# A change to a kernel

A Trainium2 kernel in Tile. Each change is traced through the code before it is run; then its result is given, and at the end why.

## The inputs

From the reference program:

~~~python
D_MODEL = 1024
BATCH = 1
SEQ = 1024
DEPTH = 1
GRID_W = 64
N_HEADS = 8
N_KV_HEADS = 2
HEAD_DIM = 64
ROPE_THETA = 10000.0
Q_BLOCK = 128
SSD_D_INNER = 1024
SSD_HEAD_DIM = 64
SSD_N_HEADS = SSD_D_INNER // SSD_HEAD_DIM
SSD_GROUPS = 2
SSD_HEADS_PER_GROUP = SSD_N_HEADS // SSD_GROUPS
SSD_D_STATE = 128
SSD_CONV_W = 5
SSD_CHUNK = 128
PEER_HEADS = 8
PEER_N_KEYS = 128
PEER_N_EXPERTS = PEER_N_KEYS * PEER_N_KEYS
PEER_D_QUERY = 256
PEER_D_HALF = PEER_D_QUERY // 2
PEER_TOPK = 16
PEER_TOKEN_BLOCK = 128
N_BRANCH = 2
EPS = 1e-6
ATT_Q_W = N_HEADS * HEAD_DIM
ATT_KV_W = N_KV_HEADS * HEAD_DIM
SSD_XBC_W = SSD_D_INNER + 2 * SSD_GROUPS * SSD_D_STATE
GATE_W = N_BRANCH * D_MODEL
IN_W = ATT_Q_W + 2 * ATT_KV_W + SSD_D_INNER + SSD_XBC_W + 2 * SSD_N_HEADS + GATE_W
kernel_name = 'hybrid_gqa_ssd_peer_encoder_block'
~~~

The reference program's inputs, by name, type and shape:

~~~text
x: float32 [1, 1024, 1024]
c: float32 [1, 1024]
ada_w: float32 [1, 1024, 6144]
ada_b: float32 [1, 6144]
norm1_w: float32 [1, 1024]
w_in: float32 [1, 1024, 5408]
q_gain: float32 [1, 64]
k_gain: float32 [1, 64]
conv_w: float32 [1, 5, 1536]
conv_b: float32 [1, 1536]
dt_bias_f: float32 [1, 16]
dt_bias_b: float32 [1, 16]
a_log_f: float32 [1, 16]
a_log_b: float32 [1, 16]
d_skip: float32 [1, 16]
ssd_norm_w: float32 [1, 1024]
w_attn_up: float32 [1, 512, 1024]
w_ssd_up: float32 [1, 1024, 1024]
w_out: float32 [1, 1024, 1024]
norm2_w: float32 [1, 1024]
peer_w_query: float32 [1, 1024, 2048]
peer_keys1: float32 [1, 8, 128, 128]
peer_keys2: float32 [1, 8, 128, 128]
peer_u: float32 [1, 16384, 1024]
peer_v: float32 [1, 16384, 1024]
final_norm_w: float32 [1024]
~~~

## The kernel

This version passes the check below. Parts that the changes do not touch are left out, as marked.

~~~python
from contextlib import ExitStack
import numpy as np
import concourse.bass as bass
import concourse.tile as tile
from concourse import mybir
from concourse._compat import with_exitstack
F32 = mybir.dt.float32
FR = mybir.dt.float32r
BF = mybir.dt.bfloat16
I32 = mybir.dt.int32
U32 = mybir.dt.uint32
AF = mybir.ActivationFunctionType
OP = mybir.AluOpType
AX = mybir.AxisListType
PSUM = bass.MemoryType.PSUM
D = 1024
S = 1024
NB = 2
NT = S // 128
TB = NB * 128
TA = S - TB
CUTS = [(0, TB), (TB, TA // 2), (TB + TA // 2, TA // 2)]
EPS = 1e-6
NEG = -3.0e38
EG = 3
NPARK = 52
BSTEP = 3
FSTEP = 2
NROW = 5
GTB = 1
GB = 6
RATE = 0.33
VB = 3
M0 = 2
TBLK = 64
C_ADAB, C_N1, C_N2, C_FN, C_SN, C_CW, C_CB, C_DS, C_QG, C_KG = 0, 48, 56, 64, 72, 80, 140, 152, 160, 161
N_COLS = 162
K_ID, K_SEL, K_ONE, N_KA = 0, 128, 640, 768
K_BSEL, K_HSEL, K_QSEL, K_U, K_L, K_GT, K_LT, N_KB = 0, 32, 1056, 1568, 1696, 1824, 1952, 2080
K_IO, K_I50, N_KR = 0, 128, 178
PARKED = [c for c in range(128) if (c + 1) * NPARK // 128 > c * NPARK // 128]
PAIRS = [(a, b) for a in range(16) for b in range(16) if (a + 1) * (b + 1) <= 16]
LENS = [16 // (a + 1) for a in range(16)]
STARTS = [sum(LENS[:a]) for a in range(16)]
NCAND = len(PAIRS)
def constants():
# ... lines 47 to 51 left out
    ka[:, K_ONE:K_ONE + 128] = 1.0
    kb = np.zeros((128, N_KB), np.float32)
    kb[p, K_BSEL + p // 64] = 1.0
    for j in range(8):
        for s in range(2):
            kb[2 * j + s, K_HSEL + 128 * j + 64 * s:K_HSEL + 128 * j + 64 * s + 64] = 1.0
    for i in range(4):
        for s in range(2):
            kb[32 * i + s, K_QSEL + 128 * i + 64 * s:K_QSEL + 128 * i + 64 * s + 64] = 1.0
    kb[:, K_U:K_U + 128] = p[:, None] <= p[None, :]
    kb[:, K_L:K_L + 128] = p[:, None] >= p[None, :]
    kb[:, K_GT:K_GT + 128] = p[:, None] > p[None, :]
    kb[:, K_LT:K_LT + 128] = p[:, None] < p[None, :]
    kr = np.zeros((128, N_KR), np.float32)
    kr[:, K_IO:K_IO + 128] = p[None, :]
    kr[:, K_I50:K_I50 + NCAND] = np.arange(NCAND)[None, :]
    return {"ka": ka, "kb": kb, "kr": kr}
def rope_tables():
    inv = (np.float32(10000.0) ** (-np.arange(0, 32, 2, dtype=np.float32) / np.float32(32))).astype(np.float32)
    t = np.arange(S)
    row, col = (t // 64).astype(np.float32), (t % 64).astype(np.float32)
    tab = np.zeros((2, 128, S), np.float32)
    for p in range(128):
        d = p % 64
        ang = (row if d < 32 else col) * inv[d % 16]
        tab[0, p] = np.cos(ang)
        tab[1, p] = np.sin(ang) * (-1.0 if d % 32 < 16 else 1.0)
    return tab
@with_exitstack
def block(ctx, tc, A, out, dbg=None):
    nc = tc.nc
    dbg = dbg or {}
    V, ACT, PE, POOL = nc.vector, nc.scalar, nc.tensor, nc.gpsimd
    def dump(name, i, ap):
        if name in dbg:
            nc.sync.dma_start(dbg[name][i], ap)
    def pool(name, side="left", space=None):
        kw = {"space": space} if space is not None else {"side": side}
        return tc.alloc_tile_pool(name=name, bufs=1, reuse_waits="tile", **kw)
    dram = ctx.enter_context(tc.tile_pool(name="dram", bufs=1, space=bass.MemoryType.DRAM))
    const = ctx.enter_context(tc.tile_pool(name="const", bufs=1))
    ka = const.tile([128, N_KA], F32, name="ka")
    nc.sync.dma_start(ka, A["ka"])
    cols = const.tile([128, N_COLS], F32, name="cols")
    nc.sync.dma_start(cols, A["cols"])
    rows = const.tile([128, 64], F32, name="rows")
    nc.sync.dma_start(rows, A["rows"].to_broadcast([128, 64]))
    mod = const.tile([128, 48], F32, name="mod")
    A1 = const.tile([128, 8], F32, name="A1")
    A2 = const.tile([128, 8], F32, name="A2")
    ident = ka[:, K_ID:K_ID + 128]
    one = ka[:, K_ONE:K_ONE + 128]
    def scratch(shape, name):
        return dram.tile(shape, F32, name=name)
    z_d = scratch([128, 8, S], "z_d")
    g_d = scratch([16, 128, S], "g_d")
    xs_d = scratch([128, 12, S], "xs_d")
    sb_d = scratch([7, 128, D], "sb_d")
# ... lines 110 to 114 left out
    def f32(t):
        return t.bitcast(F32)
    def v2(ap):
        return ap.rearrange("p (s w) -> p s w", s=2)
    def split(src, hi, lo, eng=None):
        ACT.copy(hi, src)
        (eng or POOL).tensor_tensor(lo, src, f32(hi), op=OP.subtract)
    wp = pool("wp")
    def weights(src, kd):
        raw = wp.tile([128, 8, 128], F32, name="wr", bufs=2)
        nc.sync.dma_start(raw[:, :kd], src)
        hi = wp.tile([128, 8, 128], FR, name="wh", bufs=2)
        lo = wp.tile([128, 8, 128], FR, name="wl", bufs=2)
        split(raw[:, :kd], hi[:, :kd], lo[:, :kd])
        return hi, lo
    kbp = pool("kbp")
    kb = kbp.tile([128, N_KB], F32, name="kb")
    mU, mL = kb[:, K_U:K_U + 128], kb[:, K_L:K_L + 128]
    mGT, mLT = kb[:, K_GT:K_GT + 128], kb[:, K_LT:K_LT + 128]
    mr = kbp.tile([128, 2, 128], FR, name="mr")
    def mm3(o, w, x, first, last):
        (wh, wl), (xh, xl) = w, x
        PE.matmul(o, lhsT=wh, rhs=xh, start=first, stop=False)
        PE.matmul(o, lhsT=wh, rhs=xl, start=False, stop=False)
        PE.matmul(o, lhsT=wl, rhs=xh, start=False, stop=last)
    def sums(sq, acc, n, first, last, sel=None):
        q = n // 4
        for i in range(4):
            PE.matmul(acc[32 * i:32 * i + 32, :q], lhsT=one[:, 0:32] if sel is None else sel,
                      rhs=sq[:, i * q:(i + 1) * q], start=first, stop=last)
    def rstd(p, acc, n, scale):
        q = n // 4
        t, r, w = (p.tile([128, q], F32, name=f"rstd{i}_{q}") for i in range(3))
        V.tensor_scalar(t, acc[:, :q], scale, EPS, op0=OP.mult, op1=OP.add)
        ACT.activation(r, t, AF.Sqrt)
        V.reciprocal(r, r)
        for _ in range(2):
            V.tensor_tensor(w, r, r, op=OP.mult)
            V.scalar_tensor_tensor(w, w, -0.5, t, op0=OP.mult, op1=OP.mult)
            V.scalar_tensor_tensor(r, w, 1.5, r, op0=OP.add, op1=OP.mult)
        return r
    def rbcast(o, rs, n, sel=None):
        q = n // 4
        w = min(n, 512)
        for i in range(4):
            s, at = divmod(i * q, w)
            dst = o[:, s, at:at + q] if n > 512 else o[:, at:at + q]
            PE.matmul(dst, lhsT=(ka[:, K_SEL + 128 * i:K_SEL + 128 * (i + 1)] if sel is None else sel[:, 128 * i:128 * (i + 1)]),
                      rhs=rs, start=True, stop=True, skip_group_check=True)
        return o if n > 512 else o[:, :n]
    psA = pool("psA", space=PSUM)
    def P2():
        return psA.tile([128, 2, 512], F32, name="pa", bufs=3)
    def P1():
        return psA.tile([128, 512], F32, name="pb", bufs=2)
    hp = pool("hp", "right")
    hh = hp.tile([128, 8, S], FR, name="hh")
    hl = hp.tile([128, 8, S], FR, name="hl")
    adap = pool("adap")
    cs = adap.tile([128, D], F32, name="cs")
    p0 = pool("p0")
    xt = p0.tile([128, 8, S], F32, name="xt")
    for m in range(8):
        nc.sync.dma_start(xt[:, m], A["xT"][:, m])
    nc.sync.dma_start(cs, A["cv"].to_broadcast([128, D]))
    ACT.activation(cs, cs, AF.Silu)
    def ada(i0, i1):
        for i in range(i0, i1):
            at = adap.tile([128, D], F32, name="at", bufs=3)
            nc.sync.dma_start(at, A["adaT"][i])
            V.scalar_tensor_tensor(at, at, 1.0, cs, op0=OP.mult, op1=OP.mult, accum_out=mod[:, i:i + 1])
        V.tensor_add(mod[:, i0:i1], mod[:, i0:i1], cols[:, C_ADAB + i0:C_ADAB + i1])
    acc = P1()
    for m in range(8):
        sq = p0.tile([128, S], F32, name="sq", bufs=2)
        ACT.activation(sq, xt[:, m], AF.Square)
        sums(sq, acc, S, m == 0, m == 7)
    ada(0, 16)
    nc.sync.dma_start(kb, A["kb"])
    V.scalar_tensor_tensor(A1, mod[:, 8:16], 1.0, cols[:, C_N1:C_N1 + 8], op0=OP.add, op1=OP.mult)
    rb = rbcast(P2(), rstd(p0, acc, S, 1.0 / D), S)
    for m in range(8):
        t = p0.tile([128, S], F32, name="ht", bufs=2)
        V.scalar_tensor_tensor(v2(t), v2(xt[:, m]), A1[:, m:m + 1], rb, op0=OP.mult, op1=OP.mult)
        ACT.activation(hh[:, m], t, AF.Identity, bias=mod[:, m:m + 1], scale=1.0)
        V.scalar_tensor_tensor(hl[:, m], t, mod[:, m:m + 1], f32(hh)[:, m], op0=OP.add, op1=OP.subtract)
    p0.release()
    def w_in(m, dest):
        wh, wl = weights(A["wi"][m], 8)
        for j in range(2):
            o = dest(j)
            for kd in range(8):
                js = slice(j * 512, (j + 1) * 512)
                mm3(o, (wh[:, kd], wl[:, kd]), (hh[:, kd, js], hl[:, kd, js]), kd == 0, kd == 7)
            yield j, o
    pq = pool("pq", "right")
    qs = [pq.tile([128, S], FR, name=f"qs{h}") for h in range(8)]
    kh = [pq.tile([128, S], FR, name=f"kh{h}") for h in range(2)]
    kl = [pq.tile([128, S], FR, name=f"kl{h}") for h in range(2)]
    vs = pq.tile([128, 8, 2, 2, 64], FR, name="vs")
    pr = pool("pr")
    cos = pr.tile([128, S], F32, name="cos")
    sin = pr.tile([128, S], F32, name="sin")
    nc.sync.dma_start(cos, A["rope"][0])
    nc.sync.dma_start(sin, A["rope"][1])
    def raw_tile(m):
        raw = pr.tile([128, S], F32, name="raw", bufs=2)
        o = P2()
        for j, oj in w_in(m, lambda j: o[:, j]):
            ACT.copy(raw[:, j * 512:(j + 1) * 512], oj)
        return raw
    for m in (4, 0, 1, 2, 3, 5):
        raw = raw_tile(m)
        if m == 5:
            o = P2()
            for b in range(8):
                PE.transpose(o[:, b // 4, (b % 4) * 128:(b % 4 + 1) * 128], raw[:, b * 128:(b + 1) * 128], ident)
            ov = o.rearrange("p s (b k d) -> p (s b) k d", b=4, k=2)
            ACT.copy(vs[:, :, :, 0, :], ov)
            V.tensor_tensor(vs[:, :, :, 1, :], ov, f32(vs)[:, :, :, 0, :], op=OP.subtract)
            continue
        sq = pr.tile([128, S], F32, name="sq")
        ACT.activation(sq, raw, AF.Square)
        acc = P1()
        sums(sq, acc, S, True, True, kb[:, K_BSEL:K_BSEL + 32])
        rb = rbcast(P2(), rstd(pr, acc, S, 1.0 / 64), S, kb[:, K_QSEL:K_QSEL + 512])
        g = cols[:, C_KG:C_KG + 1] if m == 4 else cols[:, C_QG:C_QG + 1]
        V.scalar_tensor_tensor(v2(raw), v2(raw), g, rb, op0=OP.mult, op1=OP.mult)
        sw = pr.tile([128, S], F32, name="sw")
        V.stream_shuffle(sw, raw, list(range(16, 32)) + list(range(16)))
        POOL.tensor_tensor(raw, raw, cos, op=OP.mult)
        V.tensor_tensor(sw, sw, sin, op=OP.mult)
        V.tensor_tensor(raw, raw, sw, op=OP.add)
        dump("qk", m, raw)
        a, b = raw[0:64], raw[64:128]
        if m < 4:
            e, f = qs[2 * m], qs[2 * m + 1]
            ACT.copy(e[0:64], a)
            V.tensor_tensor(e[64:128], a, f32(e)[0:64], op=OP.subtract)
            ACT.copy(f[64:128], b)
            V.tensor_tensor(f[0:64], b, f32(f)[64:128], op=OP.subtract)
        else:
            for g, src in ((0, a), (1, b)):
                own = f32(kh[g])[g * 64:g * 64 + 64]
                for s in range(2):
                    ACT.copy(kh[g][s * 64:s * 64 + 64], src)
                for s in range(2):
                    V.tensor_tensor(kl[g][s * 64:s * 64 + 64], src, own, op=OP.subtract)
    ada(16, 48)
    V.scalar_tensor_tensor(A2, mod[:, 32:40], 1.0, cols[:, C_N2:C_N2 + 8], op0=OP.add, op1=OP.mult)
    dump("mod", slice(None), mod)
    pr.release()
    adap.release()
    psA.release()
    psB = pool("psB", space=PSUM)
    pt = pool("pt", "right")
    drp = pool("drp")
    dr = drp.tile([32, S], F32, name="dr")
    pc = pool("pc")
    def conv_tiles():
        for m in (8, 9, 10, 11, 12, 0, 1, 2, 3, 4, 5, 6, 7):
            if m == 12:
                for j, o in w_in(18, lambda j: psB.tile([128, 512], F32, name="w", bufs=1)):
                    ACT.copy(dr[:, j * 512:(j + 1) * 512], o[0:32])
                yield
                continue
            pad = pc.tile([128, S + 4], F32, name="pad")
            POOL.memset(pad[:, 0:2], 0.0)
            POOL.memset(pad[:, S + 2:S + 4], 0.0)
            for j, o in w_in(6 + m, lambda j: psB.tile([128, 512], F32, name="w", bufs=1)):
                ACT.copy(pad[:, 2 + j * 512:2 + (j + 1) * 512], o)
            cv = pc.tile([128, S], F32, name="cv", bufs=2)
            for k in range(5):
                w = cols[:, C_CW + 5 * m + k:C_CW + 5 * m + k + 1]
                if k == 0:
                    V.tensor_scalar(cv, pad[:, 0:S], w, None, op0=OP.mult)
                else:
                    V.scalar_tensor_tensor(cv, pad[:, k:k + S], w, cv, op0=OP.mult, op1=OP.add)
            ACT.activation(cv, cv, AF.Silu, bias=cols[:, C_CB + m:C_CB + m + 1], scale=1.0)
            nc.sync.dma_start(xs_d[:, m], cv)
            yield
    def attention(g, qb):
        P = []
        for r in range(4):
            h = 4 * g + r
            o = psB.tile([128, 2, 512], F32, name="s", bufs=2)
            for j in range(2):
                for i, kk in enumerate((kh[g], kl[g])):
                    PE.matmul(o[:, j], lhsT=qs[h][:, qb * 128:(qb + 1) * 128], rhs=kk[:, j * 512:(j + 1) * 512],
                              start=(i == 0), stop=(i == 1))
            st = pt.tile([128, 4], F32, name="st", bufs=6)
            V.tensor_reduce(st[:, 0:1], o, axis=AX.XY, op=OP.max)
            V.tensor_scalar(st[:, 1:2], st[:, 0:1], -0.125, None, op0=OP.mult)
            p = pt.tile([128, S], F32, name="p", bufs=5)
            ACT.activation(v2(p), o, AF.Exp, bias=st[:, 1:2], scale=0.125, accum_out=st[:, 2:3])
            V.reciprocal(st[:, 3:4], st[:, 2:3])
            V.tensor_scalar(p, p, st[:, 3:4], None, op0=OP.mult)
            P.append(p)
        oo = psB.tile([128, 512], F32, name="oo")
        for sb in range(8):
            tp = psB.tile([128, 512], F32, name="tp", bufs=2)
            for r in range(4):
                PE.transpose(tp[:, r * 128:(r + 1) * 128], P[r][:, sb * 128:(sb + 1) * 128], ident)
            th = pt.tile([128, 512], FR, name="th", bufs=2)
            tl = pt.tile([128, 512], FR, name="tl", bufs=2)
            split(tp, th, tl, V)
            w = vs[:, sb, g].rearrange("p a d -> p (a d)")
            PE.matmul(oo, lhsT=w, rhs=th, start=(sb == 0), stop=False)
            PE.matmul(oo, lhsT=w, rhs=tl, start=False, stop=(sb == 7))
        low = pt.tile([64, 512], F32, name="low")
        ACT.copy(low, oo[64:128, :])
        at = pt.tile([128, 2, 128], F32, name="at", bufs=2)
        for s in range(2):
            V.tensor_tensor(at[s * 64:s * 64 + 64], oo.rearrange("p (m s q) -> p s m q", m=2, s=2)[0:64, s],
                            low.rearrange("p (m s q) -> p s m q", m=2, s=2)[:, s], op=OP.add)
        nc.sync.dma_start(att_d[:, 2 * g:2 * g + 2, qb * 128:(qb + 1) * 128], at)
    conv = conv_tiles()
    for g in range(2):
        for qb in range(8):
            attention(g, qb)
            next(conv, None)
    for _ in conv:
        pass
    dump("att", slice(None), att_d)
    pc.release()
    pt.release()
    pq.release()
    psB.release()
    psC = pool("psC", space=PSUM)
    def C2():
        return psC.tile([128, 2, 512], F32, name="pa", bufs=2)
    def C1():
        return psC.tile([128, 512], F32, name="pb", bufs=3)
    dtp = pool("dtp")
    av = dtp.tile([128, 8, 32], F32, name="av")
    avh = dtp.tile([128, 8, 32], FR, name="avh")
    avl = dtp.tile([128, 8, 32], FR, name="avl")
    dt = dtp.tile([128, 8, 32], F32, name="dt")
    dd = dtp.tile([128, 8, 32], F32, name="dd")
    tot = dtp.tile([128, 8, 32], F32, name="tot")
    ysum = dtp.tile([128, S // 4], F32, name="ysum")
    ss = pool("ss")
    la1 = []
    def W1():
        return psC.tile([128, 512], F32, name="w", bufs=1)
    part1 = []
    def fill():
        for m in range(24):
            for j, o in w_in(19 + m, lambda j: W1()):
                t = ss.tile([128, 512], F32, name="zg", bufs=2)
                js = slice(j * 512, (j + 1) * 512)
                if m < 8:
                    ACT.activation(t, o, AF.Silu)
                    nc.sync.dma_start(z_d[:, m, js], t)
                else:
                    ACT.copy(t, o)
                    nc.sync.dma_start(g_d[m - 8, :, js], t)
                yield
        hp.release()
        p = pool("la1", "right")
        am = p.tile([128, 8, S], FR, name="am")
        la1.append(p)
        la1.append(part1)
        for m in range(4):
            for j in range(2):
                js = slice(j * 512, (j + 1) * 512)
                t = p.tile([128, 512], F32, name="gt", bufs=3)
                nc.sync.dma_start(t, att_d[:, m, js])
                split(t, am[:, m, js], am[:, 4 + m, js])
        for m in range(8):
            wh, wl = weights(A["wau"][m], 4)
            part1.append(p.tile([128, S], F32, name="mh", bufs=8))
            for j in range(2):
                js = slice(j * 512, (j + 1) * 512)
                gt = p.tile([128, 512], F32, name="gt", bufs=3)
                nc.sync.dma_start(gt, g_d[m, :, js])
                ACT.activation(gt, gt, AF.Sigmoid)
                o = W1()
                for kd in range(4):
                    mm3(o, (wh[:, kd], wl[:, kd]), (am[:, kd, js], am[:, 4 + kd, js]), kd == 0, kd == 3)
                V.tensor_tensor(part1[m][:, js], o, gt, op=OP.mult)
                yield
    filler = fill()
    def step(k):
        for _ in range(k):
            next(filler, None)
    def discretize():
        o = C1()
        for c in range(8):
            PE.transpose(o[:, 32 * c:32 * c + 32], dr[:, c * 128:(c + 1) * 128], ident[0:32, 0:32])
        wd = pool("wd", "right")
        w5 = wd.tile([128, 5, 8, 32], F32, name="w5")
        e_, s_, q_, p_, vv = (w5[:, i] for i in range(5))
        V.tensor_tensor(vv, o[:, :256].rearrange("p (c h) -> p c h", c=8),
                        rows[:, 0:32].unsqueeze(1).to_broadcast([128, 8, 32]), op=OP.add)
        V.scalar_tensor_tensor(e_, vv, -1.0, vv, op0=OP.mult, op1=OP.max)
        ACT.activation(e_, e_, AF.Exp, scale=-1.0)
        V.tensor_scalar(s_, e_, 2.0, None, op0=OP.add)
        V.reciprocal(s_, s_)
        V.tensor_tensor(s_, s_, e_, op=OP.mult)
        V.tensor_tensor(q_, s_, s_, op=OP.mult)
        V.tensor_scalar(p_, q_, 1.0 / 17, None, op0=OP.mult)
        for k in (15, 13, 11, 9, 7, 5, 3):
            V.scalar_tensor_tensor(p_, p_, 1.0 / k, q_, op0=OP.add, op1=OP.mult)
        V.scalar_tensor_tensor(p_, p_, 1.0, s_, op0=OP.add, op1=OP.mult)
        V.tensor_scalar(vv, vv, 0.0, None, op0=OP.max)
        V.scalar_tensor_tensor(dt, p_, 2.0, vv, op0=OP.mult, op1=OP.add)
        ea = wd.tile([128, 32], F32, name="ea")
        ACT.activation(ea, rows[:, 32:64], AF.Exp)
        V.scalar_tensor_tensor(av, dt, -1.0, ea.unsqueeze(1).to_broadcast([128, 8, 32]), op0=OP.mult, op1=OP.mult)
        split(av, avh, avl)
        dump("dt", slice(None), dt)
        wd.release()
        af = av.rearrange("p c h -> p (c h)")
        o = C2()
        PE.matmul(o[:, 0, :256], lhsT=mGT, rhs=af, start=True, stop=True)
        PE.matmul(o[:, 1, :256], lhsT=mLT, rhs=af, start=True, stop=True)
        for d in range(2):
            ACT.activation(dd[:, :, 16 * d:16 * d + 16],
                           o[:, d, :256].rearrange("p (c h) -> p c h", c=8)[:, :, 16 * d:16 * d + 16], AF.Exp)
        V.tensor_tensor(dd, dd, dt, op=OP.mult)
# ... lines 436 to 440 left out
    def tokens(c):
        cl = slice(c * 128, (c + 1) * 128)
        xc = ss.tile([128, 12, 128], F32, name="xc", bufs=2)
        nc.sync.dma_start(xc, xs_d[:, :, cl])
        o = C2()
        for m in range(8):
            PE.transpose(o[:, m // 4, (m % 4) * 128:(m % 4 + 1) * 128], xc[:, m], ident)
        xk = ss.tile([128, D], F32, name="xk")
        ACT.copy(v2(xk), o)
        return xc, xk
    def states(c, d, xc, xk):
# ... lines 452 to 454 left out
        bk = ss.tile([128, 256], F32, name="bk")
        ACT.copy(bk, o[:, :256])
        xd = ss.tile([128, D], F32, name="xd")
# ... lines 458 to 463 left out
    def advance(src, o, c, d):
        dst = ss.tile([128, D], F32, name="St", bufs=2)
        if src is None:
            ACT.copy(v2(dst), o)
            return dst
        t = ss.tile([128, D], F32, name="adv")
        V.tensor_tensor(t.rearrange("p (h d) -> p h d", h=16), src.rearrange("p (h d) -> p h d", h=16),
                        tot[:, c, 16 * d:16 * d + 16].unsqueeze(2).to_broadcast([128, 16, 64]), op=OP.mult)
        V.tensor_tensor(v2(dst), o, v2(t), op=OP.add)
        return dst
    def outputs(c, xc, xk, Sf):
# ... lines 475 to 479 left out
        cb = ss.tile([128, 2, 2, 128], F32, name="cb")
# ... lines 481 to 486 left out
        dec = ss.tile([16, 2, 128], F32, name="dec")
        ACT.activation(dec, o[0:16, :256].rearrange("p (d l) -> p d l", d=2), AF.Exp)
        Sb = None
        if c < 7:
            Sb = ss.tile([128, D], F32, name="Sb")
# ... lines 492 to 494 left out
        for g in range(2):
            R = []
            for d, msk in ((0, mU), (1, mL)):
                for nm, src in (("h", avh), ("l", avl)):
                    r = ss.tile([128, 8, 128], FR, name=f"r{d}{nm}")
# ... lines 500 to 507 left out
            E = ss.tile([128, 8, 128], F32, name="E")
            ACT.activation(E.rearrange("p (s h) l -> p s (h l)", s=2), o, AF.Exp)
            M = ss.tile([128, 8, 128], F32, name="M", bufs=2)
            POOL.tensor_tensor(M, cb[:, 1, g:g + 1].to_broadcast([128, 8, 128]),
                               dt[:, c, 16 + 8 * g:24 + 8 * g].unsqueeze(2).to_broadcast([128, 8, 128]), op=OP.mult)
            for r in range(8):
                V.scalar_tensor_tensor(M[:, r], cb[:, 0, g], dt[:, c, 8 * g + r:8 * g + r + 1], M[:, r],
                                       op0=OP.mult, op1=OP.add)
            V.tensor_tensor(M, M, E, op=OP.mult)
            y = C1()
# ... lines 518 to 522 left out
            for d in dirs:
                for j in range(4):
                    PE.matmul(od[:, d, j * 128:(j + 1) * 128],
                              lhsT=kb[0:16, K_HSEL + 128 * (4 * g + j):K_HSEL + 128 * (4 * g + j + 1)],
                              rhs=dec[:, d], start=True, stop=True, skip_group_check=True)
            de = ss.tile([128, 2, 512], F32, name="de", bufs=2)
            ACT.copy(de[:, ds], od[:, ds])
            of = C2()
            for d in dirs:
                st = (Sf, Sb)[d]
                for j in range(4):
                    hs = slice((8 * g + 2 * j) * 64, (8 * g + 2 * j + 2) * 64)
                    PE.matmul(of[:, d, j * 128:(j + 1) * 128], lhsT=st[:, hs], rhs=xc[:, 10 + g],
                              start=True, stop=True, skip_group_check=True)
            V.tensor_tensor(de[:, ds], of[:, ds], de[:, ds], op=OP.mult)
            yt = ss.tile([128, 4, 128], F32, name="yt", bufs=2)
            ytf = yt.rearrange("p a l -> p (a l)")
            V.tensor_tensor(ytf, y, de[:, dirs[0]], op=OP.add)
            if len(dirs) == 2:
                V.tensor_tensor(ytf, ytf, de[:, 1], op=OP.add)
            for j in range(4):
                m = 4 * g + j
                V.scalar_tensor_tensor(yt[:, j], xc[:, m], cols[:, C_DS + m:C_DS + m + 1], yt[:, j], op0=OP.mult, op1=OP.add)
            zt = ss.tile([128, 4, 128], F32, name="zt")
            nc.sync.dma_start(zt, z_d[:, 4 * g:4 * g + 4, cl_(c)])
# ... lines 548 to 550 left out
            if g == 0:
                oq = C1()
                qr = slice(32 * (c // 2), 32 * (c // 2) + 32)
            for j in range(4):
                PE.matmul(oq[qr, :128], lhsT=one[:, 0:32], rhs=zt[:, j], start=(g == 0 and j == 0),
                          stop=(g == 1 and j == 3))
            step(FSTEP)
        ACT.copy(ysum[qr, (c % 2) * 128:(c % 2) * 128 + 128], oq[qr, :128])
    def cl_(c):
        return slice(c * 128, (c + 1) * 128)
    discretize()
    Sb = None
# ... lines 563 to 573 left out
    step(10 ** 6)
    ss.release()
    psC.release()
    psD = pool("psD", space=PSUM)
    def P2():
        return psD.tile([128, 2, 512], F32, name="pa", bufs=2)
    def P1():
        return psD.tile([128, 512], F32, name="pb", bufs=4)
    def flat(ap):
        return ap.rearrange("p s w -> p (s w)")
    rb = flat(rbcast(P2(), rstd(dtp, ysum, S, 1.0 / D), S))
    dtp.release()
    drp.release()
    kbp.release()
    la1, part1 = la1
    bp = pool("bp")
    h2t = bp.tile([128, NB, D], F32, name="h2t")
    bidx = bp.tile([128, NB, 128], I32, name="bidx")
    bg = bp.tile([128, NB, 128], F32, name="bg")
    hx = pool("hx")
    la = pool("la")
    def halves(nm, dt):
        return [(la.tile([128, TB], dt, name="b" + nm, bufs=8), hx.tile([128, TA], dt, name="a" + nm, bufs=8))
                for _ in range(8)]
    def part(x, m, t0, n):
        return x[m][0][:, t0:t0 + n] if t0 < TB else x[m][1][:, t0 - TB:t0 - TB + n]
    def long(name, bufs=2):
        return la.tile([128, S], F32, name=name, bufs=bufs)
    def spread(t, hi, lo, m):
        for t0, n in ((0, TB), (TB, TA)):
            split(t[:, t0:t0 + n], part(hi, m, t0, n), part(lo, m, t0, n))
    def product(w, xh, xl, consume):
        wh, wl = w
        for t0, n in CUTS:
            o = P1()[:, :n]
            for kd in range(8):
                mm3(o, (wh[:, kd], wl[:, kd]), (part(xh, kd, t0, n), part(xl, kd, t0, n)), kd == 0, kd == 7)
            consume(t0, n, o)
    yy = halves("h", F32)
    for m in range(8):
        for t0, n in ((0, TB), (TB, TA)):
            nc.sync.dma_start(part(yy, m, t0, n), y_d[:, m, t0:t0 + n])
    yh, yl = halves("h", FR), halves("l", FR)
    for m in range(8):
        t = long("t")
        for t0, n in ((0, TB), (TB, TA)):
            V.scalar_tensor_tensor(t[:, t0:t0 + n], part(yy, m, t0, n), cols[:, C_SN + m:C_SN + m + 1], rb[:, t0:t0 + n],
                                   op0=OP.mult, op1=OP.mult)
        spread(t, yh, yl, m)
        dump("ssd", m, t)
    ml = la1.tile([128, 8, S], FR, name="am")
    mh = []
    for m in range(8):
        gt = long("gt")
        nc.sync.dma_start(gt, g_d[8 + m])
        ACT.activation(gt, gt, AF.Sigmoid)
        def gate(t0, n, o):
            V.tensor_tensor(gt[:, t0:t0 + n], o, gt[:, t0:t0 + n], op=OP.mult)
        product(weights(A["wsu"][m], 8), yh, yl, gate)
        V.tensor_tensor(gt, gt, part1[m], op=OP.add)
        mh.append(la1.tile([128, S], FR, name="mh", bufs=8))
        split(gt, mh[m], ml[:, m])
        dump("merged", m, gt)
    x1 = halves("h", F32)
    acc = P1()
    for m in range(8):
        xt = long("gt")
        nc.sync.dma_start(xt, A["xT"][:, m])
        wh, wl = weights(A["wo"][m], 8)
        sq = long("sq")
        for t0, n in CUTS:
            o = P1()[:, :n]
            for kd in range(8):
                mm3(o, (wh[:, kd], wl[:, kd]), (mh[kd][:, t0:t0 + n], ml[:, kd, t0:t0 + n]), kd == 0, kd == 7)
            V.scalar_tensor_tensor(part(x1, m, t0, n), o, mod[:, 16 + m:17 + m], xt[:, t0:t0 + n],
                                   op0=OP.mult, op1=OP.add)
        for t0, n in ((0, TB), (TB, TA)):
            nc.sync.dma_start(x1_d[:, m, t0:t0 + n], part(x1, m, t0, n))
            ACT.activation(sq[:, t0:t0 + n], part(x1, m, t0, n), AF.Square)
        sums(sq, acc, S, m == 0, m == 7)
    la1.release()
    rb = flat(rbcast(P2(), rstd(la, acc, S, 1.0 / D), S))
    xh, xl = halves("h", FR), halves("l", FR)
    tb = la.tile([128, 8, TB], F32, name="tb")
    for m in range(8):
        sh = mod[:, 24 + m:25 + m]
        t = long("t")
        for t0, n in ((0, TB), (TB, TA)):
            V.scalar_tensor_tensor(t[:, t0:t0 + n], part(x1, m, t0, n), A2[:, m:m + 1], rb[:, t0:t0 + n],
                                   op0=OP.mult, op1=OP.mult)
        ACT.activation(tb[:, m], t[:, :TB], AF.Identity, bias=sh, scale=1.0)
        ACT.activation(t[:, TB:], t[:, TB:], AF.Identity, bias=sh, scale=1.0)
        split(tb[:, m], xh[m][0], xl[m][0])
        split(t[:, TB:], xh[m][1], xl[m][1])
        dump("h2", (m, slice(None), slice(0, TB)), tb[:, m])
        dump("h2", (m, slice(None), slice(TB, S)), t[:, TB:])
    h2h, h2l = ([x[m][1] for m in range(8)] for x in (xh, xl))
    rt = pool("rt", "right")
    kr = rt.tile([128, N_KR], F32, name="kr")
    nc.sync.dma_start(kr, A["kr"])
    iota = kr[:, K_IO:K_IO + 128]
    best = rt.tile([128, NT, 2, 8, 16], F32, name="best")
    where = rt.tile([128, NT, 2, 8, 16], U32, name="where")
    sp = pool("sp", "right")
    keys = sp.tile([128, 16, 128], F32, name="keys")
    nc.sync.dma_start(keys, A["keys"])
    def score(m):
        h, x = divmod(m, 2)
        q = sp.tile([128, S], F32, name="q", bufs=2)
        def keep(t0, n, o):
            ACT.copy(q[:, t0:t0 + n], o)
        product(weights(A["wq"][m], 8), xh, xl, keep)
        o = P2()
# ... lines 687 to 689 left out
        s = sp.tile([128, NT, 128], F32, name="s", bufs=4)
        ACT.copy(s.rearrange("p (u b) k -> p u (b k)", u=2), o)
        for b in range(NT):
            t = sp.tile([128, 128], F32, name="st", bufs=2)
# ... lines 694 to 711 left out
    def route(blk):
        def T(shape, name, dt=F32, bufs=1):
            return rd.tile(shape, dt, name=name, bufs=bufs)
# ... lines 715 to 781 left out
    def across(ef):
        o = P1()
        for i in range(3):
            PE.transpose(o[:, i * 128:(i + 1) * 128], ef[:, i], ident)
        ig = rd.tile([128, 3, 128], F32, name="rig", bufs=2)
        ACT.copy(ig.rearrange("p a b -> p (a b)"), o[:, :384])
        return ig
    def final(p, src, t0, n, x1):
# ... lines 790 to 792 left out
        for m in range(8):
            V.scalar_tensor_tensor(x1[:, m], src[:, m], mod[:, 40 + m:41 + m], x1[:, m], op0=OP.mult, op1=OP.add)
            sq = p.tile([128, n], F32, name="fsq", bufs=2)
# ... lines 796 to 801 left out
    def fetched():
        for b in range(NB):
            a = rp.tile([128, 128], F32, name="ba", bufs=2)
            acc = rp.tile([128, D], F32, name="bacc")
            def dot(s, r):
                V.scalar_tensor_tensor(r, r, 1.0, h2t[:, b], op0=OP.mult, op1=OP.mult, accum_out=a[:, s:s + 1])
            def axpy(s, r):
                if s == 0:
                    V.tensor_scalar(acc, r, a[:, 0:1], None, op0=OP.mult)
                else:
                    V.scalar_tensor_tensor(acc, r, a[:, s:s + 1], acc, op0=OP.mult, op1=OP.add)
            for tab, use in ((A["u"], dot), (A["v"], axpy)):
                ahead = []
                for s in range(128):
                    r = rp.tile([128, D], F32, name="br", bufs=NROW)
# ... lines 817 to 830 left out
            x1 = rp.tile([128, 8, 128], F32, name="br", bufs=NROW)
# ... lines 832 to 835 left out
    def pump(k):
        nonlocal credit
        credit += k
        while credit >= 1:
            credit -= 1
            next(fetch, None)
    W2 = TA // 2
    dn = pool("dn")
    def table(p, src, name, bufs):
        raw = wp.tile([128, 8, 128], F32, name="wr", bufs=2)
        nc.sync.dma_start(raw, src)
        hi = p.tile([128, 8, 128], FR, name=name + "h", bufs=bufs)
        lo = p.tile([128, 8, 128], FR, name=name + "l", bufs=bufs)
        split(raw, hi, lo)
        return hi, lo
    def va(ap):
        return ap.rearrange("p (s w) -> p s w", s=2)
    U = {}
    order = PARKED + [c for c in range(128) if c not in PARKED]
    tables = iter(order)
    def utab():
        c = next(tables, None)
        if c is not None:
            U[c] = table(wp, A["uT"][c], "w", 2)
    utab()
    utab()
    def hidden_parts(c):
# ... lines 863 to 870 left out
        a = dn.tile([128, TA], F32, name="a", bufs=2)
# ... lines 872 to 874 left out
    def parking():
        for i, c in enumerate(PARKED):
            for a in hidden_parts(c):
                if a is not None:
                    nc.sync.dma_start(a_d[i], a)
                yield
# ... lines 881 to 884 left out
    def quad(ig, t):
        x = gp.tile([128, 2, 4, 128], F32, name="quad", bufs=GB)
        V.tensor_tensor(x, iota.unsqueeze(1).unsqueeze(1).to_broadcast([128, 2, 4, 128]),
                        ig[:, 0:2, t:t + 4].unsqueeze(3).to_broadcast([128, 2, 4, 128]), op=OP.is_equal)
        if t % 8:
            POOL.tensor_tensor(x[:, 1], x[:, 1], ig[:, 2, t:t + 4].unsqueeze(2).to_broadcast([128, 4, 128]), op=OP.mult)
        else:
            for j in range(4):
                ACT.activation(x[:, 1, j], x[:, 1, j], AF.Identity, scale=ig[:, 2, t + j:t + j + 1])
        return x
    def place(stg, q, x):
        o = P1()
        ov = o.rearrange("p (i t) -> p i t", t=4)
        for j in range(4):
            PE.matmul(ov[:, :, j], lhsT=x[:, 1, j], rhs=x[:, 0, j], start=True, stop=True, skip_group_check=True)
        for k in range(2):
            ACT.copy(stg[k][:, :, q * 4:q * 4 + 4], ov[:, 64 * k:64 * k + 64])
    def routes(blks):
        for b in blks:
            yield from route(b)
    def quads():
        for blk in range(NB, NT):
            at = across(routed.pop(blk))
            for t in range(0, 128, 4):
                if t % TBLK == 0:
                    stg = [gp.tile([128, 64, TBLK], F32, name="stg", bufs=3) for _ in range(2)]
                yield blk, t, stg, quad(at, t)
    def routing(blks):
        for b in blks:
            yield from route(b)
    for _ in route(NB):
# ... lines 916 to 934 left out
        for _ in g:
# ... lines 936 to 942 left out
    acc = d2.tile([128, 8, TA], F32, name="acc")
    POOL.memset(acc, 0.0)
    groups = [range(i, min(i + EG, 128)) for i in range(0, 128, EG)]
    W = {}
    def turns(grp):
        full = [k for k in range(len(grp)) if grp[k] not in PARKED]
        return full[:1] + [k for k in range(len(grp)) if grp[k] in PARKED] + full[1:]
    jobs = []
    def tick(us):
        if jobs:
            jobs.pop(0)()
        pump(us * RATE)
    def hidden(c):
        for a in hidden_parts(c):
            tick(1.93)
        return a
    def parked(c):
        a = dn.tile([128, TA], F32, name="a", bufs=2)
        nc.sync.dma_start(a, a_d[PARKED.index(c)])
        return a
    def weigh(c, a, gt):
        av_ = a.rearrange("p (b t) -> p b t", t=TBLK)
        V.tensor_tensor(av_, av_, gt, op=OP.mult)
        wh = d2.tile([128, TA], FR, name="Wh", bufs=EG + 1)
        wl = d2.tile([128, TA], FR, name="Wl", bufs=EG + 1)
        split(a, wh, wl, V)
        W[c] = (wh, wl)
    T = {}
    def vtab(c, u):
        raw = d2.tile([128, 4, 128], F32, name="vr", bufs=VB)
        nc.sync.dma_start(raw, A["v"][128 * c:128 * (c + 1), 512 * u:512 * u + 512].rearrange("p (a b) -> p a b", a=4))
        hi = d2.tile([128, 4, 128], FR, name=f"vh{u}", bufs=EG)
        lo = d2.tile([128, 4, 128], FR, name=f"vl{u}", bufs=EG)
        split(raw, hi, lo)
        T[c, u] = (hi, lo)
# ... lines 978 to 995 left out
    for gi, grp in enumerate(groups):
        gt = d2.tile([128, TA // TBLK, EG, TBLK], F32, name="gt", bufs=GTB)
# ... lines 998 to 1001 left out
        def w0():
            weigh(c0, a0, gt[:, :, todo[0]])
# ... lines 1004 to 1027 left out
    for t in range(0, TA, W4):
        x1 = d3.tile([128, 8, W4], F32, name="x1", bufs=2)
# ... lines 1030 to 1037 left out
_INS = ["xT", "cv", "adaT", "wi", "wau", "wsu", "wo", "wq", "keys", "u", "uT", "v", "cols", "rows", "ka", "kb", "kr", "rope"]
def lay_out(x, c, ada_w, ada_b, norm1_w, w_in, q_gain, k_gain, conv_w, conv_b, dt_bias_f, dt_bias_b, a_log_f, a_log_b,
            d_skip, ssd_norm_w, w_attn_up, w_ssd_up, w_out, norm2_w, peer_w_query, peer_keys1, peer_keys2, peer_u, peer_v,
            final_norm_w):
    def tiles(w):
        k, n = w.shape
        return w.reshape(k // 128, 128, n // 128, 128).transpose(2, 1, 0, 3).reshape(n // 128, 128, k)
    def col(a):
        return a.reshape(-1, 128).T
# ... lines 1047 to 1049 left out
    cols = np.concatenate([
        col(ada_b[0]), col(norm1_w[0]), col(norm2_w[0]), col(final_norm_w), col(ssd_norm_w[0]),
        conv_w[0].T.reshape(12, 128, 5).transpose(1, 0, 2).reshape(128, 60), col(conv_b[0]),
        col(np.repeat(d_skip[0], 64)), col(np.tile(q_gain[0], 2)), col(np.tile(k_gain[0], 2))], axis=1)
# ... lines 1054 to 1062 left out
_SHAPES = {"wi": (43, 128, 8, 128), "wsu": (8, 128, 8, 128), "wo": (8, 128, 8, 128), "wq": (16, 128, 8, 128)}
def build(nc, arrays, out, dbg=None):
    A = {}
    for n in _INS:
        a = arrays[n]
        A[n] = nc.dram_tensor(n, a.shape, mybir.dt.from_np(a.dtype), kind="ExternalInput").ap()
    with tile.TileContext(nc) as tc:
        block(tc, A, out, dbg)
def prepare(inputs):
    arr = lay_out(**{n: np.asarray(a) for n, a in inputs.items()})
    return {n: np.ascontiguousarray(a.reshape(_SHAPES.get(n, a.shape))) for n, a in arr.items()}
def kernel(**inputs):
    import concourse.bacc as bacc
    from concourse.bass_utils import run_bass_kernel_spmd
    arrays = prepare(inputs)
    nc = bacc.Bacc("TRN2", target_bir_lowering=False, num_devices=1)
    out = nc.dram_tensor("out", (128, 8, S), F32, kind="ExternalOutput").ap()
    build(nc, arrays, out)
    r = run_bass_kernel_spmd(nc, [arrays], core_ids=[0])
    o = r.results[0]["out"]
    return np.ascontiguousarray(o.transpose(2, 1, 0).reshape(1, S, D))
~~~

## The check

Each version is built for the chip and then run in the instruction-level simulator with its race detector on. The run must end, and the outputs must be finite and agree with the reference within bounds. A version can fail by a data race, a semaphore race, a deadlock, NaN or inf, wrong values, a read of memory that it has not written, or a refusal by the build. The simulator fills memory that was never written with NaN and refuses most reads of bytes that still belong to an earlier tile. Tile gives a tile its slot at its first write; tiles of one tag take their slots in the order in which the code first writes them, while other ready work may be reordered; a deadlock over slots is found when the kernel is built.

## Change 1, to the kernel above

~~~diff
--- before.py
+++ after.py
@@ -28,6 +28,8 @@
 FSTEP = 2
 NROW = 5
 GTB = 1
+PB = 7
+CK = 3
 GB = 6
 RATE = 0.33
 VB = 3
@@ -36,7 +38,7 @@
 C_ADAB, C_N1, C_N2, C_FN, C_SN, C_CW, C_CB, C_DS, C_QG, C_KG = 0, 48, 56, 64, 72, 80, 140, 152, 160, 161
 N_COLS = 162
 K_ID, K_SEL, K_ONE, N_KA = 0, 128, 640, 768
-K_BSEL, K_HSEL, K_QSEL, K_U, K_L, K_GT, K_LT, N_KB = 0, 32, 1056, 1568, 1696, 1824, 1952, 2080
+K_BSEL, K_QSEL, N_KN, K_HSEL, K_U, K_L, K_GT, K_LT, N_KB = 0, 32, 544, 544, 1568, 1696, 1824, 1952, 2080
 K_IO, K_I50, N_KR = 0, 128, 178
 PARKED = [c for c in range(128) if (c + 1) * NPARK // 128 > c * NPARK // 128]
 PAIRS = [(a, b) for a in range(16) for b in range(16) if (a + 1) * (b + 1) <= 16]
@@ -127,11 +129,6 @@
         lo = wp.tile([128, 8, 128], FR, name="wl", bufs=2)
         split(raw[:, :kd], hi[:, :kd], lo[:, :kd])
         return hi, lo
-    kbp = pool("kbp")
-    kb = kbp.tile([128, N_KB], F32, name="kb")
-    mU, mL = kb[:, K_U:K_U + 128], kb[:, K_L:K_L + 128]
-    mGT, mLT = kb[:, K_GT:K_GT + 128], kb[:, K_LT:K_LT + 128]
-    mr = kbp.tile([128, 2, 128], FR, name="mr")
     def mm3(o, w, x, first, last):
         (wh, wl), (xh, xl) = w, x
         PE.matmul(o, lhsT=wh, rhs=xh, start=first, stop=False)
@@ -170,34 +167,34 @@
     hp = pool("hp", "right")
     hh = hp.tile([128, 8, S], FR, name="hh")
     hl = hp.tile([128, 8, S], FR, name="hl")
-    adap = pool("adap")
-    cs = adap.tile([128, D], F32, name="cs")
     p0 = pool("p0")
     xt = p0.tile([128, 8, S], F32, name="xt")
     for m in range(8):
         nc.sync.dma_start(xt[:, m], A["xT"][:, m])
-    nc.sync.dma_start(cs, A["cv"].to_broadcast([128, D]))
-    ACT.activation(cs, cs, AF.Silu)
-    def ada(i0, i1):
+    def ada(i0, i1, new, cs):
         for i in range(i0, i1):
-            at = adap.tile([128, D], F32, name="at", bufs=3)
+            at = new()
             nc.sync.dma_start(at, A["adaT"][i])
             V.scalar_tensor_tensor(at, at, 1.0, cs, op0=OP.mult, op1=OP.mult, accum_out=mod[:, i:i + 1])
         V.tensor_add(mod[:, i0:i1], mod[:, i0:i1], cols[:, C_ADAB + i0:C_ADAB + i1])
+    def condition(cs):
+        nc.sync.dma_start(cs, A["cv"].to_broadcast([128, D]))
+        ACT.activation(cs, cs, AF.Silu)
+        return cs
+    cs = condition(p0.tile([128, D], F32, name="cs"))
     acc = P1()
     for m in range(8):
         sq = p0.tile([128, S], F32, name="sq", bufs=2)
         ACT.activation(sq, xt[:, m], AF.Square)
         sums(sq, acc, S, m == 0, m == 7)
-    ada(0, 16)
-    nc.sync.dma_start(kb, A["kb"])
+    ada(0, 16, lambda: p0.tile([128, D], F32, name="at", bufs=8), cs)
     V.scalar_tensor_tensor(A1, mod[:, 8:16], 1.0, cols[:, C_N1:C_N1 + 8], op0=OP.add, op1=OP.mult)
     rb = rbcast(P2(), rstd(p0, acc, S, 1.0 / D), S)
     for m in range(8):
         t = p0.tile([128, S], F32, name="ht", bufs=2)
         V.scalar_tensor_tensor(v2(t), v2(xt[:, m]), A1[:, m:m + 1], rb, op0=OP.mult, op1=OP.mult)
         ACT.activation(hh[:, m], t, AF.Identity, bias=mod[:, m:m + 1], scale=1.0)
-        V.scalar_tensor_tensor(hl[:, m], t, mod[:, m:m + 1], f32(hh)[:, m], op0=OP.add, op1=OP.subtract)
+        (V if m % 2 else POOL).scalar_tensor_tensor(hl[:, m], t, mod[:, m:m + 1], f32(hh)[:, m], op0=OP.add, op1=OP.subtract)
     p0.release()
     def w_in(m, dest):
         wh, wl = weights(A["wi"][m], 8)
@@ -213,18 +210,19 @@
     kl = [pq.tile([128, S], FR, name=f"kl{h}") for h in range(2)]
     vs = pq.tile([128, 8, 2, 2, 64], FR, name="vs")
     pr = pool("pr")
+    kb = pr.tile([128, N_KN], F32, name="kb")
+    nc.sync.dma_start(kb, A["kb"][:, :N_KN])
     cos = pr.tile([128, S], F32, name="cos")
     sin = pr.tile([128, S], F32, name="sin")
     nc.sync.dma_start(cos, A["rope"][0])
     nc.sync.dma_start(sin, A["rope"][1])
     def raw_tile(m):
-        raw = pr.tile([128, S], F32, name="raw", bufs=2)
+        raw = pr.tile([128, S], F32, name="raw", bufs=3)
         o = P2()
         for j, oj in w_in(m, lambda j: o[:, j]):
             ACT.copy(raw[:, j * 512:(j + 1) * 512], oj)
         return raw
-    for m in (4, 0, 1, 2, 3, 5):
-        raw = raw_tile(m)
+    def heads(m, raw):
         if m == 5:
             o = P2()
             for b in range(8):
@@ -232,7 +230,7 @@
             ov = o.rearrange("p s (b k d) -> p (s b) k d", b=4, k=2)
             ACT.copy(vs[:, :, :, 0, :], ov)
             V.tensor_tensor(vs[:, :, :, 1, :], ov, f32(vs)[:, :, :, 0, :], op=OP.subtract)
-            continue
+            return
         sq = pr.tile([128, S], F32, name="sq")
         ACT.activation(sq, raw, AF.Square)
         acc = P1()
@@ -260,17 +258,22 @@
                     ACT.copy(kh[g][s * 64:s * 64 + 64], src)
                 for s in range(2):
                     V.tensor_tensor(kl[g][s * 64:s * 64 + 64], src, own, op=OP.subtract)
-    ada(16, 48)
-    V.scalar_tensor_tensor(A2, mod[:, 32:40], 1.0, cols[:, C_N2:C_N2 + 8], op0=OP.add, op1=OP.mult)
-    dump("mod", slice(None), mod)
+    before = None
+    for m in (4, 0, 1, 5, 2, 3):
+        raw = raw_tile(m)
+        if before is not None:
+            heads(*before)
+        before = (m, raw)
+    heads(*before)
     pr.release()
-    adap.release()
     psA.release()
     psB = pool("psB", space=PSUM)
     pt = pool("pt", "right")
     drp = pool("drp")
     dr = drp.tile([32, S], F32, name="dr")
     pc = pool("pc")
+    half = pc.tile([128, 12], F32, name="half")
+    V.tensor_scalar(half, cols[:, C_CB:C_CB + 12], 0.5, None, op0=OP.mult)
     def conv_tiles():
         for m in (8, 9, 10, 11, 12, 0, 1, 2, 3, 4, 5, 6, 7):
             if m == 12:
@@ -289,12 +292,14 @@
                 if k == 0:
                     V.tensor_scalar(cv, pad[:, 0:S], w, None, op0=OP.mult)
                 else:
-                    V.scalar_tensor_tensor(cv, pad[:, k:k + S], w, cv, op0=OP.mult, op1=OP.add)
-            ACT.activation(cv, cv, AF.Silu, bias=cols[:, C_CB + m:C_CB + m + 1], scale=1.0)
+                    (V if k < CK else POOL).scalar_tensor_tensor(cv, pad[:, k:k + S], w, cv, op0=OP.mult, op1=OP.add)
+            th = pc.tile([128, S], F32, name="th")
+            ACT.activation(th, cv, AF.Tanh, bias=half[:, m:m + 1], scale=0.5)
+            ACT.activation(cv, cv, AF.Identity, bias=half[:, m:m + 1], scale=0.5)
+            POOL.scalar_tensor_tensor(cv, th, 1.0, cv, op0=OP.add, op1=OP.mult)
             nc.sync.dma_start(xs_d[:, m], cv)
             yield
-    def attention(g, qb):
-        P = []
+    def probabilities(g, qb):
         for r in range(4):
             h = 4 * g + r
             o = psB.tile([128, 2, 512], F32, name="s", bufs=2)
@@ -305,11 +310,12 @@
             st = pt.tile([128, 4], F32, name="st", bufs=6)
             V.tensor_reduce(st[:, 0:1], o, axis=AX.XY, op=OP.max)
             V.tensor_scalar(st[:, 1:2], st[:, 0:1], -0.125, None, op0=OP.mult)
-            p = pt.tile([128, S], F32, name="p", bufs=5)
+            p = pt.tile([128, S], F32, name="p", bufs=PB)
             ACT.activation(v2(p), o, AF.Exp, bias=st[:, 1:2], scale=0.125, accum_out=st[:, 2:3])
             V.reciprocal(st[:, 3:4], st[:, 2:3])
             V.tensor_scalar(p, p, st[:, 3:4], None, op0=OP.mult)
-            P.append(p)
+            yield p
+    def values(g, qb, P):
         oo = psB.tile([128, 512], F32, name="oo")
         for sb in range(8):
             tp = psB.tile([128, 512], F32, name="tp", bufs=2)
@@ -321,18 +327,29 @@
             w = vs[:, sb, g].rearrange("p a d -> p (a d)")
             PE.matmul(oo, lhsT=w, rhs=th, start=(sb == 0), stop=False)
             PE.matmul(oo, lhsT=w, rhs=tl, start=False, stop=(sb == 7))
+            yield
         low = pt.tile([64, 512], F32, name="low")
         ACT.copy(low, oo[64:128, :])
-        at = pt.tile([128, 2, 128], F32, name="at", bufs=2)
+        at = pt.tile([128, 2, 128], F32, name="at")
         for s in range(2):
             V.tensor_tensor(at[s * 64:s * 64 + 64], oo.rearrange("p (m s q) -> p s m q", m=2, s=2)[0:64, s],
                             low.rearrange("p (m s q) -> p s m q", m=2, s=2)[:, s], op=OP.add)
         nc.sync.dma_start(att_d[:, 2 * g:2 * g + 2, qb * 128:(qb + 1) * 128], at)
     conv = conv_tiles()
+    vals = iter(())
     for g in range(2):
         for qb in range(8):
-            attention(g, qb)
+            P = []
+            for p in probabilities(g, qb):
+                P.append(p)
+                next(vals, None)
+                next(vals, None)
+            for _ in vals:
+                pass
+            vals = values(g, qb, P)
             next(conv, None)
+    for _ in vals:
+        pass
     for _ in conv:
         pass
     dump("att", slice(None), att_d)
@@ -345,6 +362,12 @@
         return psC.tile([128, 2, 512], F32, name="pa", bufs=2)
     def C1():
         return psC.tile([128, 512], F32, name="pb", bufs=3)
+    kbp = pool("kbp")
+    kb = kbp.tile([128, N_KB], F32, name="kb")
+    nc.sync.dma_start(kb, A["kb"])
+    mU, mL = kb[:, K_U:K_U + 128], kb[:, K_L:K_L + 128]
+    mGT, mLT = kb[:, K_GT:K_GT + 128], kb[:, K_LT:K_LT + 128]
+    mr = kbp.tile([128, 2, 128], FR, name="mr")
     dtp = pool("dtp")
     av = dtp.tile([128, 8, 32], F32, name="av")
     avh = dtp.tile([128, 8, 32], FR, name="avh")
@@ -583,8 +606,8 @@
         return ap.rearrange("p s w -> p (s w)")
     rb = flat(rbcast(P2(), rstd(dtp, ysum, S, 1.0 / D), S))
     dtp.release()
+    kbp.release()
     drp.release()
-    kbp.release()
     la1, part1 = la1
     bp = pool("bp")
     h2t = bp.tile([128, NB, D], F32, name="h2t")
@@ -621,6 +644,9 @@
                                    op0=OP.mult, op1=OP.mult)
         spread(t, yh, yl, m)
         dump("ssd", m, t)
+    ada(16, 48, lambda: long("sq"), condition(long("t")))
+    V.scalar_tensor_tensor(A2, mod[:, 32:40], 1.0, cols[:, C_N2:C_N2 + 8], op0=OP.add, op1=OP.mult)
+    dump("mod", slice(None), mod)
     ml = la1.tile([128, 8, S], FR, name="am")
     mh = []
     for m in range(8):
~~~

### Trace

1. Hunks in order.
 - Constants: `PB = 7`, `CK = 3`; K offsets re-laid, `N_KN = 544`.
 - `kbp`, `kb`, `mr` move from before `psA` to after `psC`.
 - `adap` removed; `ada` takes `new, cs`; columns 0..15 use `p0`; odd/even `hl` writes split over V and POOL.
 - `pr` gets a short `kb`; `raw` has 3 slots; `heads` runs one tile late, in order 4,0,1,5,2,3.
 - Conv: taps 3 and 4 on POOL, Silu replaced by Tanh and Identity, new tiles `half` and `th`.
 - Attention is split into `probabilities` and `values`; tag `p` has 7 slots, `at` has 1.
 - Releases become `dtp`, `kbp`, `drp`.
 - `ada(16, 48)` and `A2` move behind the `yy` loop, using tags `t` and `sq` of `la`.

2. Do the K offsets overlap? BSEL is 0..31, QSEL is 32..543, HSEL is 544..1567 (1024 wide), U is 1568, then 1696, 1824, 1952 and the end at 2080. `constants` writes `kb` through the same names, so host and kernel agree. The short copy `A["kb"][:, :N_KN]` covers `K_BSEL+32` and `K_QSEL+512 = 544` exactly.

3. Which `kb` does each reader see? `heads` reads the enclosing name `kb` at its call, when it is bound to the `pr` tile. All six calls precede `pr.release()`. `rbcast` without `sel` reads `ka`. The conv and attention code reads no `kb`. The long `kb` is bound, loaded by DMA, and its views `mU, mL, mGT, mLT` are taken before `outputs` and `discretize` run. No printed code writes or reads `mr` between its old place and its new one; its uses fall in left-out lines after the new place.

4. Are pools released in stack order? Left: `wp, p0` then p0 out; `pr` out; `drp, pc`, pc out; `kbp, dtp, ss`, then out as ss, dtp, kbp, drp. Right: `hp, pq, pt`, then pt, pq, and hp inside `fill`. Each release takes the top of its side.

5. First phase: `cs` in `p0` is written by DMA and Silu before `ada(0,16)`. `at` has 8 slots for 16 tiles, each released after its accumulate. `p0` holds 32768 + 4096 + 8192 + 32768 + 3072 + 8192 = 89088 bytes, against 65536 on the right: no pressure.

6. Is the POOL `scalar_tensor_tensor` legal? Operands at `hl` are `t`, `mod`, `f32(hh)` and `hl`, all SBUF; in conv they are `pad`, `w`, `cv`, `th`, all SBUF. So the bar on GpSimd and PSUM from the Trainium skill's "PSUM — Partial Sum Buffer" page is not touched. Whether this opcode exists on that engine is something the Trainium skill does not say; POOL already runs `tensor_tensor` into an FR tile in `split`. This remains a small residual risk. The warning of "GPSIMD Engine Reference" concerns reads of partitions another core wrote in the preceding Pool instruction. Here `memset`, taps 3 and 4 and the final product stay on the same partitions, and each dependency is also tracked on the tiles.

7. Conv arithmetic: with x the sum of taps and b the bias, `half` = b/2. `th` = tanh((x+b)/2), then `cv` = (x+b)/2, then (th+1)·cv = (x+b)·sigmoid(x+b), which is Silu. `th` reads `cv` before the Identity overwrites it, a tracked write after read. Taps: k=0 V scalar, k=1,2 V, k=3,4 POOL, each accumulating on `cv`. `half` covers 12 columns; m reaches 11 outside the `dr` case.

8. The `heads` pipeline: trip m=4 makes raw only; trip 0 makes raw 0 and then heads 4; the last trip makes raw 3 and then heads 2; the trailing call does heads 3. At most two raws are live against 3 slots. m=5 returns early after writing `vs`. All of `qs`, `kh`, `kl`, `vs` are written before attention. PSUM is 3·2 + 2 = 8 banks, as declared before.

9. The attention pipeline: first block, `vals` is empty, so four `p` tiles are made. Second block: after p0 two `next` calls do sb 0,1; after p1 sb 2,3; after p2 sb 4,5; p3 is made; then sb 6,7. The eighth `next` stops at the yield after sb=7, and `for _ in vals` runs the `low` and `at` tail. After the last block the drain loop does the same. Every block writes its `att_d` slice.

10. Does `PB = 7` lock up? At p3 of the second block, 4 old tiles plus 3 new ones fill 7 slots. The Exp of p3 needs the slot of old P[0], whose last readers are the transposes of sb=6 and 7, later in the code. Is there a cycle? Those transposes need `tp` slots (2), freed by the ACT copy and V subtract of earlier sb; `th`/`tl` slots are freed by matmuls into `oo`. None of them reads p3, its `s` bank or its `st`. Tag order constrains only `p` against `p`, and no other `p` write is needed by sb 6 or 7. Other ready work may pass the stalled Exp, so old P[0] is released and p3 gets its slot. A middle block (say the ninth, at g=1, qb=0) has the same 4+3 count. Order 2·r keeps `oo` single: the next block's `oo` is first written only after the old tail in code. It closes on the scheduling rule, not on program order, so it is the point with most weight.

11. `s` 4 banks, `w` 1, `oo` 1, `tp` 2: 8 banks. The `oo` group stays open while QK matmuls write `s` banks; no other group starts in the `oo` bank, so its written-bits survive.

12. SBUF in this phase, in bytes padded to 32. Right: hp 65536; pq 32768 + 16384 + 8192 = 57344; pt 192 + 28672 + 4096 + 4096 + 2048 + 1024 = 40128; sum 163008. Left: const 3072 + 672 + 256 + 192 + 32 + 32 = 4256; wp 24576; drp 4096; pc 64 + 4128 + 8192 + 4096 = 16480; sum 49408. Total 212416. The Trainium skill's "SBUF — State Buffer" page gives 224 − 16 = 208 KiB = 212992. It fits with a few hundred bytes over. Small builder constants could eat some of this, but not visibly all.

13. The `pr` phase: 2176 + 8192 + 12288 + 4096 + 4096 + 3072 = 33920 in `pr`, plus 4256 + 24576 and 122880: 185632, ample. The `psC` phase holds the same pools as before in another order.

14. The late `ada`: `condition(long("t"))` takes a `t` slot after the m=7 tile, and m=6's release frees it. `long("sq")` cycles 2 slots over 32 tiles. The next `t` write is in the h2 loop, after the last `cs` read, with another slot besides. Who reads mod 16..47 or `A2` earlier? `mod[:, 16+m]` is read in the `wo` loop, `A2` and `mod[:, 24+m]` after it, and 40+m in `final`; all follow. Both tags already existed with 2 slots at the same size, so `la` does not grow.

15. Bytes of `kbp` reuse those of `pc`: the DMA into long `kb` waits on released tiles by tile-level reuse, as every other pool does.

16. Weighing: no fault was found. The riskiest access is the Exp write into the eighth `p` tile, closed by `next(vals, None)` work that depends on nothing of p3. After it come the margin of a few hundred bytes and the POOL opcode. The forecast is a pass, with build refusal or a slot deadlock as the likeliest ways to be wrong.

Verdict before the run: it passes the check (chance of passing: 80 in 100).

### Result

The version was refused by the build.

~~~text
ValueError: I-223: Engine Pool is invalid for TensorScalarPtr instruction. Must be DVE. A scalar_tensor_tensor runs only on the Vector engine (DVE), and the compiler refuses the program. Use nc.vector.scalar_tensor_tensor
  line 1106, in kernel: build(nc, arrays, out)
  line 1096, in build: block(tc, A, out, dbg)
  line 197, in block: (V if m % 2 else POOL).scalar_tensor_tensor(hl[:, m], t, mod[:, m:m + 1], f32(hh)[:, m], op0=OP.add, op1=OP.subtract)
~~~

## Trying a fix

Step 6 left this open as the POOL opcode risk. I-223 settles it: scalar_tensor_tensor becomes TensorScalarPtr, which Pool refuses. Line 197 stops first, at m=0; taps k=3,4 (CK=3) and the closing conv product repeat the slip. All three need tensor_tensor on POOL.

~~~diff
--- before.py
+++ after.py
@@ -195,5 +195,9 @@
         V.scalar_tensor_tensor(v2(t), v2(xt[:, m]), A1[:, m:m + 1], rb, op0=OP.mult, op1=OP.mult)
         ACT.activation(hh[:, m], t, AF.Identity, bias=mod[:, m:m + 1], scale=1.0)
-        (V if m % 2 else POOL).scalar_tensor_tensor(hl[:, m], t, mod[:, m:m + 1], f32(hh)[:, m], op0=OP.add, op1=OP.subtract)
+        if m % 2:
+            V.scalar_tensor_tensor(hl[:, m], t, mod[:, m:m + 1], f32(hh)[:, m], op0=OP.add, op1=OP.subtract)
+        else:
+            POOL.tensor_tensor(t, t, mod[:, m:m + 1].to_broadcast([128, S]), op=OP.add)
+            POOL.tensor_tensor(hl[:, m], t, f32(hh)[:, m], op=OP.subtract)
     p0.release()
     def w_in(m, dest):
@@ -288,14 +292,18 @@
                 ACT.copy(pad[:, 2 + j * 512:2 + (j + 1) * 512], o)
             cv = pc.tile([128, S], F32, name="cv", bufs=2)
+            th = pc.tile([128, S], F32, name="th")
             for k in range(5):
                 w = cols[:, C_CW + 5 * m + k:C_CW + 5 * m + k + 1]
                 if k == 0:
                     V.tensor_scalar(cv, pad[:, 0:S], w, None, op0=OP.mult)
+                elif k < CK:
+                    V.scalar_tensor_tensor(cv, pad[:, k:k + S], w, cv, op0=OP.mult, op1=OP.add)
                 else:
-                    (V if k < CK else POOL).scalar_tensor_tensor(cv, pad[:, k:k + S], w, cv, op0=OP.mult, op1=OP.add)
-            th = pc.tile([128, S], F32, name="th")
+                    POOL.tensor_tensor(th, pad[:, k:k + S], w.to_broadcast([128, S]), op=OP.mult)
+                    POOL.tensor_tensor(cv, cv, th, op=OP.add)
             ACT.activation(th, cv, AF.Tanh, bias=half[:, m:m + 1], scale=0.5)
             ACT.activation(cv, cv, AF.Identity, bias=half[:, m:m + 1], scale=0.5)
-            POOL.scalar_tensor_tensor(cv, th, 1.0, cv, op0=OP.add, op1=OP.mult)
+            POOL.tensor_tensor(th, th, cv, op=OP.mult)
+            POOL.tensor_tensor(cv, cv, th, op=OP.add)
             nc.sync.dma_start(xs_d[:, m], cv)
             yield
~~~

The three printed places now give POOL only tensor_tensor, which it already runs with broadcast inputs and FR outputs. The tap products borrow th before Tanh overwrites it, so pc gains no bytes and the margin of a few hundred bytes stands. Writing th·cv + cv instead of (th+1)·cv changes only rounding. What remains is a fault hidden behind the refusal: the tight space in attention, the seven p slots, or the late ada. A pass is likelier than not. Chance of passing: 80 in 100.

The patched version passed the check.

The run confirms that TensorScalarPtr on Pool was the fault and that the slot, space and late `ada` risks in the forecast do not trip the check; the patched version was not run on a chip. The patch cures the fault and keeps the Pool offload, giving up fused instructions. "All three need tensor_tensor on POOL" is false: `V` would also satisfy the message. No run tested one hunk alone.

## Why change 1 failed

The case turns on which engine may issue the instruction: a `scalar_tensor_tensor` is accepted on the Vector engine and not on Pool, wherever its operands live. The rule comes from the builder's message. Before the change every printed `scalar_tensor_tensor` stood on `V`, and the printed Pool calls were `memset` and `tensor_tensor`, so none of these lines could meet it.

On a chip. The build refuses this version, so no program exists and nothing reaches a chip.

The trace in hindsight. Step 6 went wrong. It asked the right question, then left it with "POOL already runs `tensor_tensor` into an FR tile in `split`. This remains a small residual risk." That took legality from a different instruction: `tensor_tensor` has two tensor inputs and no per-partition scalar operand. Memory placement was checked, but whether the engine accepts the instruction was assumed.

The printed code gave a warning. In its printed lines the passing kernel gives Pool only `memset` and `tensor_tensor`, and the `hl` line that the change moved stood on `V`. That was no proof, but it was reason to weigh the risk higher.

Step 16 ranked the opcode below the `p` slot wait and the margin of a few hundred bytes, yet the opcode is met first, in the first phase. The byte totals of steps 5, 12 and 13 recount correctly, and the patched version passes with `PB = 7` and the same tiles.

To carry over. When a change moves an instruction to another engine, check that this exact instruction is allowed there, apart from where its operands live. On Pool a working `tensor_tensor` says nothing about `scalar_tensor_tensor`, which the builder accepts only on the Vector engine.
